# Two-layer trunk: pooling mixer, causal attention, gated convolutional feed-forward blocks

A Trainium2 kernel in Tile, and a series of changes to it. Each change is traced through the code, then its result is given.

The activations `X` stay in SBUF as eight channel-major tiles of 128 by 512; layer 0 runs a windowed-mean mixer and a feed-forward block, layer 1 causal attention and another feed-forward block. Most weights arrive by DMA in `wr` tiles and are split into a float32r high part (a `Copy` activation) and a low part (a vector subtraction), and `mm3` forms each of their products from three matmuls. In `ffn`, units 0 and 1 multiply the scaled but not yet normalised `X` held in `set1`, while `frame_rstd`, `on_all` and `blocks` prepare the normalised operands for the later units, most of which use a Strassen scheme. Tagged pools with few slots recycle weights, scratch and PSUM banks (two `P`, two `Q`, four `S`). Data dependencies order the engines, `manual_schedule` keeps the listed engines in code order, and `issue_after` queues instructions behind a given one on its engine.

## The inputs

The reference program's inputs, by name, type and shape:

~~~text
x: float32 [1, 512, 1024]
mix_norm: float32 [2, 1024]
ffn_norm: float32 [2, 1024]
pool_w: float32 [1, 4, 256, 256]
pool_b: float32 [1, 1024]
pool_scale: float32 [1, 1024]
attn_wqkv: float32 [1, 1024, 3072]
attn_q_norm: float32 [1, 64]
attn_k_norm: float32 [1, 64]
attn_rel_bias: float32 [1, 16, 513]
attn_wo: float32 [1, 1024, 1024]
ffn_w_gate: float32 [2, 1024, 2816]
ffn_w_val: float32 [2, 1024, 2816]
ffn_conv_w: float32 [2, 3, 2816]
ffn_conv_b: float32 [2, 2816]
ffn_w_out: float32 [2, 2816, 1024]
~~~

## The kernel

This version passes the check below.

~~~python
from contextlib import ExitStack, nullcontext
import concourse.bass as bass
import concourse.tile as tile
from concourse import mybir
from concourse._compat import with_exitstack
from concourse.masks import make_identity
F32 = mybir.dt.float32
F32R = mybir.dt.float32r
AF = mybir.ActivationFunctionType
OP = mybir.AluOpType
PSUM = bass.MemoryType.PSUM
P = 128
S = 512
D = 1024
KD = D // P
F = 2816
NF = F // P
H = 16
HD = 64
NPAIR = H // 2
TT = S // P
WINDOWS = (2, 4, 8, 16)
PADW = 16
BANDW = P + PADW
EPS = 1e-6
CLIP = 256
RLEN = 639
NEG = -1e30
HALF = S // 2
LINE, CONST = 512, 128
WARM = 15
BANKS = {"PQ": 2, "SS": 4}
LAG, LAGM = 2, 2
FE = (3.5, 19.5, 35.5)
FO = LAG + 6
CM = (2, 3)
KIND = "uuppp" + "s" * 17
OUT = ((0, 5), (5, 6), (11, 6), (17, 5))
GM = 6
WAIT, HOLD = 2, 3
C_MIXN = (0, 8)
C_FFNN = (16, 24)
C_PB, C_PS = 32, 40
C_CW = (48, 48 + 4 * NF)
C_QN = 48 + 8 * NF
C_KN = C_QN + 1
NCOL = C_KN + 1
@with_exitstack
def trunk(ctx: ExitStack, tc: tile.TileContext, xt, xT, cols, band, edge, poolw, gv, wout, wqk, wv, wo, rel, out):
    nc = tc.nc
    consts = ctx.enter_context(tc.tile_pool(name="consts", bufs=1))
    wp = ctx.enter_context(tc.tile_pool(name="wp", bufs=3))
    act = ctx.enter_context(tc.tile_pool(name="act", bufs=1))
    tmp = ctx.enter_context(tc.tile_pool(name="tmp", bufs=1))
    dram = ctx.enter_context(tc.tile_pool(name="dram", bufs=1, space=bass.MemoryType.DRAM))
    ps = ctx.enter_context(tc.tile_pool(name="ps", bufs=1, space=PSUM))
    X = [act.tile([P, S], F32, name=f"X{k}") for k in range(KD)]
    set1 = [act.tile([P, S], F32R, name=f"one{k}") for k in range(2 * KD)]
    two = [act.tile([P, 2 * S], F32R, name=f"two{k}") for k in range(KD)]
    set2 = [two[k // 2][:, k % 2 * S:(k % 2 + 1) * S] for k in range(2 * KD)]
    def psum(tag, name, bufs=2):
        return ps.tile([P, S], F32, name=name, tag=tag, bufs=bufs)
    tmp.tile([P, 32], F32, name="fill1")
    def g_tile(name):
        return tmp.tile([P, S], F32, name=name, tag="g", bufs=6)
    def split(raw, hi, lo, eng=None, eng_hi=None):
        if eng_hi:
            eng_hi.tensor_copy(hi, raw)
        else:
            nc.scalar.activation(hi, raw, AF.Copy)
        return (eng or nc.vector).tensor_sub(lo, raw, hi.bitcast(F32))
    def split_scaled(src, scale, hi, lo):
        nc.scalar.activation(hi, src, AF.Copy, scale=scale)
        nc.vector.scalar_tensor_tensor(lo, src, scale, hi.bitcast(F32), op0=OP.mult, op1=OP.subtract)
    def load_split(src, n, name, pool=None, eng=None, tag=(None, None), eng_hi=None):
        raw = wp.tile([P, 1024], F32, name=f"{name}_r", tag="wr")
        if pool:
            hi, lo = (pool.tile([P, n], F32R, name=f"{name}_{c}", tag=t, bufs=2 if t == "as" else 1) for c, t in zip("hl", tag))
        else:
            hi, lo = (wp.tile([P, 1024], F32R, name=f"{name}_{c}", tag=f"w{c}", bufs=2) for c in "hl")
        nc.sync.dma_start(raw[:, :n] if len(src.shape) == 2 else raw.rearrange("p (a b) -> p a b", a=src.shape[1]), src)
        split(raw[:, :n], hi[:, :n], lo[:, :n], eng, eng_hi)
        return hi, lo
    def mm3(o, sh, sl, mh, ml, first, last):
        yield nc.tensor.matmul(o, sh, mh, start=first, stop=False)
        yield nc.tensor.matmul(o, sh, ml, start=False, stop=False)
        yield nc.tensor.matmul(o, sl, mh, start=False, stop=last)
    def run(steps):
        step = None
        for step in steps:
            pass
        return step
    def rsqrt(a, y, t):
        nc.scalar.activation(t, a, AF.Ln)
        nc.scalar.activation(y, t, AF.Exp, scale=-0.5)
        nc.vector.scalar_tensor_tensor(t, y, -0.5, y, op0=OP.mult, op1=OP.mult)
        nc.vector.tensor_mul(t, t, a)
        return nc.vector.scalar_tensor_tensor(y, t, 1.5, y, op0=OP.add, op1=OP.mult)
    def small(name, n, tag="nw"):
        return tmp.tile([P, n], F32, name=name, tag=f"{tag}{n}", bufs=4)
    def sumsq(k, acc, name):
        sq = g_tile(f"{name}_sq{k}") if k else acc
        nc.scalar.activation(sq, X[k], AF.Square)
        if k:
            nc.gpsimd.tensor_add(acc, acc, sq)
    def frame_rstd(acc, name):
        st = psum("S", f"{name}_st", 4)
        for t in range(TT):
            nc.tensor.matmul(st[:, t:t + 1], acc[:, t * P:(t + 1) * P], ones, start=True, stop=True)
        a, y, t_ = (small(f"{name}_{c}", TT) for c in "ayt")
        nc.vector.tensor_scalar(a, st[:, :TT], 1.0 / D, EPS, op0=OP.mult, op1=OP.add)
        return y, rsqrt(a, y, t_)
    def on_all(y, name):
        rb = psum("S", f"{name}_rb", 4)
        for t in range(TT):
            nc.tensor.transpose(rb[:, t * P:(t + 1) * P], y[:, t:t + 1].to_broadcast([P, P]), ident)
        R = big.tile([P, S], F32, name=f"{name}_R")
        nc.vector.tensor_copy(R, rb)
        return R
    def first_weights(l, pool=None):
        return [load_split(gv[l, 0, i], 1024, f"gv{l}_0_{i}", pool, tag=(("bh", "bl"), ("as", "as"))[i]) for i in range(2)]
    def mixer(sp):
        nc.scalar.preload_act_table_set("natural_log_exp_and_others")
        XT = [sp.tile([P, D], F32, name=f"xt{t}") for t in range(TT)]
        bd = sp.tile([P, 4, BANDW], F32, name="bd")
        edg = sp.tile([PADW, 4, PADW], F32, name="edg")
        pwr = sp.tile([P, 4 * S], F32, name="pwr")
        rs = sp.tile([H, RLEN], F32, name="rs")
        nc.scalar.dma_start(edg, edge)
        for t in range(TT):
            nc.sync.dma_start(XT[t], xt[t])
            if t == 0:
                nc.sync.dma_start(bd, band)
        nc.sync.dma_start(col, cols)
        for z in range(2):
            nc.sync.dma_start(pwr[:, z * 1024:(z + 1) * 1024].rearrange("p (g n) -> p g n", g=2), poolw[:, 2 * z:2 * z + 2, :])
        raws = [wp.tile([P, 1024], F32, name=f"gv0_0_{i}_r", tag="wr") for i in range(2)]
        for i in range(2):
            nc.sync.dma_start(raws[i], gv[0, 0, i])
        for k in range(KD):
            nc.sync.dma_start(X[k], xT[:, k, :])
        nc.sync.dma_start(rs[:, :384], rel[:, CLIP + 1 - P:])
        nc.vector.memset(ones, 1.0)
        make_identity(nc, ident)
        warm = psum("S", "warm", 4)
        for i in range(WARM):
            nc.tensor.matmul(warm[:, :P], ident, ident, start=True, stop=True)
        bd0 = sp.tile([P, 4, S], F32R, name="bd0")
        bdr = sp.tile([P, 4, 3 * P], F32R, name="bdr")
        edl = sp.tile([P, 4, 2 * PADW], F32R, name="edl")[:, :, :PADW]
        nc.vector.memset(bd0[:, :, BANDW:].bitcast(F32), 0.0)
        nc.vector.memset(edl.bitcast(F32), 0.0)
        nc.vector.memset(bdr[:, :, :P].bitcast(F32), 0.0)
        nc.vector.memset(bdr[:, :, P + BANDW:].bitcast(F32), 0.0)
        ss = small("n0_s", TT + 1, "n0")
        a, y, t_ = (small(f"n0_{c}", TT) for c in "ayt")
        junk = [sp.tile([P, D], mybir.dt.bfloat16, name=f"junk{t}") for t in range(TT)]
        def squares(t, on_act, c=slice(0, D), at=None):
            o = ss[:, t:t + 1] if at is None else ss[:, at:at + 1]
            if on_act:
                nc.scalar.activation(junk[t][:, c], XT[t][:, c], AF.Square, scale=D ** -0.5, accum_out=o)
            else:
                nc.vector.tensor_tensor_reduce(out=junk[t][:, c], in0=XT[t][:, c], in1=XT[t][:, c], scale=1.0 / D, scalar=0.0,
                                               op0=OP.mult, op1=OP.add, accum_out=o)
        def hi(t, c=slice(0, D)):
            nc.scalar.activation(two[t][:, c], XT[t][:, c], AF.Copy, scale=y[:, t:t + 1])
        def lo(t):
            nc.vector.scalar_tensor_tensor(two[TT + t], XT[t], y[:, t:t + 1], two[t].bitcast(F32), op0=OP.mult, op1=OP.subtract)
        def eps(c):
            nc.vector.tensor_scalar(a[:, c], ss[:, c], EPS, None, op0=OP.add)
        halves = [slice(z * S, (z + 1) * S) for z in range(2)]
        squares(0, True, halves[0])
        squares(0, False, halves[1], TT)
        nc.vector.scalar_tensor_tensor(a[:, 0:1], ss[:, 0:1], EPS, ss[:, TT:TT + 1], op0=OP.add, op1=OP.add)
        nc.vector.tensor_copy(bd0[:, :, :BANDW], bd)
        rsqrt(a[:, 0:1], y[:, 0:1], t_[:, 0:1])
        nc.scalar.activation(bdr[:, :, P:P + BANDW], bd, AF.Copy)
        nc.gpsimd.tensor_add(edg, edg, bd[:PADW, :, :PADW])
        nc.gpsimd.tensor_copy(bd0[:PADW, :, :PADW], edg)
        nc.gpsimd.tensor_sub(edl[:PADW], edg, bd0[:PADW, :, :PADW].bitcast(F32))
        for c in halves:
            hi(0, c)
        squares(1, False)
        eps(slice(1, 2))
        lo(0)
        rsqrt(a[:, 1:2], y[:, 1:2], t_[:, 1:2])
        squares(2, True)
        squares(3, False)
        hi(1)
        eps(slice(2, TT))
        lo(1)
        rsqrt(a[:, 2:TT], y[:, 2:TT], t_[:, 2:TT])
        pw = [sp.tile([P, 4 * S], F32R, name=f"pw{c}") for c in "hl"]
        zs = [slice(z * 1024, (z + 1) * 1024) for z in range(2)]
        nc.scalar.activation(pw[0][:, zs[0]], pwr[:, zs[0]], AF.Copy)
        nc.vector.tensor_sub(pw[1][:, zs[0]], pwr[:, zs[0]], pw[0][:, zs[0]].bitcast(F32))
        for t in range(2, TT):
            hi(t)
            lo(t)
        for i in range(2):
            nc.sync.dma_start(XT[i], gv[0, 1, i])
        nc.scalar.activation(pw[0][:, zs[1]], pwr[:, zs[1]], AF.Copy)
        bs = consts.tile([P, KD], F32, name="bs")
        nc.vector.tensor_mul(bs, col[:, C_PB:C_PB + KD], col[:, C_PS:C_PS + KD])
        for k in range(4):
            nc.gpsimd.tensor_add(X[k], X[k], bs[:, k:k + 1].to_broadcast([P, S]))
        def bias(k):
            nc.scalar.activation(X[k], X[k], AF.Identity, bias=bs[:, k:k + 1])
        o = [psum("PQPQSSSS"[k], f"y{k}", 4 if k > 3 else 2) for k in range(KD)]
        def means(k, t, part):
            x = two[part * TT + t][:, k * P:(k + 1) * P]
            if t == 0:
                n = HALF if part else S
                nc.tensor.matmul(o[k][:, :n], x, bd0[:, k // 2, :n], start=part == 0, stop=False)
                if part:
                    nc.tensor.matmul(o[k][:, :PADW], two[0][:, k * P:(k + 1) * P], edl[:, k // 2, :], start=False, stop=False)
            else:
                u = min(t, 2) * P
                nc.tensor.matmul(o[k][:, u:u + HALF], x, bdr[:, k // 2, u + P - t * P:u + P - t * P + HALF], start=False,
                                 stop=t == TT - 1 and part == 1)
        for t, part in ((0, 0), (0, 1), (1, 0), (1, 1), (2, 0), (3, 0)):
            for k in range(KD):
                means(k, t, part)
        for k in range(0, KD, 4):
            for t in (2, 3):
                for j in range(k, k + 4):
                    means(j, t, 1)
        first = [[wp.tile([P, 1024], F32R, name=f"gv0_0_{i}_{c}", tag=f"w{c}", bufs=2) for c in "hl"] for i in range(2)]
        for k in range(KD):
            split_scaled(o[k], col[:, C_MIXN[0] + k:C_MIXN[0] + k + 1], set1[k], set1[KD + k])
            if k == 3:
                nc.vector.tensor_sub(pw[1][:, zs[1]], pwr[:, zs[1]], pw[0][:, zs[1]].bitcast(F32))
        for k in range(4, KD):
            bias(k)
        acc = g_tile("f0_acc")
        sq = [acc]
        def square(k):
            if k:
                sq.append(g_tile(f"f0_sq{k}"))
            nc.scalar.activation(sq[k], X[k], AF.Square)
            if 0 < k < 4:
                nc.gpsimd.tensor_add(acc, acc, sq[k])
        def parts_of(k):
            split_scaled(X[k], col[:, C_FFNN[0] + k:C_FFNN[0] + k + 1], set1[k], set1[KD + k])
        second = [(two[1 + 2 * i], two[5 + 2 * i]) for i in range(2)]
        for k in range(KD):
            g, j = divmod(k, 2)
            hi, lo = (w[:, g * S:(g + 1) * S].rearrange("p (c d) -> p c d", c=2) for w in pw)
            o_ = psum("PQPQSSSS"[k], f"po{k}", 4 if k > 3 else 2)
            for c in range(2):
                s = slice(j * P, (j + 1) * P)
                run(mm3(o_, hi[:, c, s], lo[:, c, s], set1[2 * g + c], set1[KD + 2 * g + c], c == 0, c == 1))
            nc.vector.scalar_tensor_tensor(X[k], o_, col[:, C_PS + k:C_PS + k + 1], X[k], op0=OP.mult, op1=OP.add)
            if k in (1, 2):
                split(raws[k - 1], *first[k - 1])
            if k:
                parts_of(k - 1)
            if k > 1:
                square(k - 2)
            if k == KD - 1:
                nc.scalar.activation(second[0][0], XT[0], AF.Copy)
        nc.vector.tensor_add(sq[4], sq[4], sq[5])
        parts_of(KD - 1)
        for k in (KD - 2, KD - 1):
            square(k)
        nc.scalar.activation(second[1][0], XT[1], AF.Copy)
        nc.vector.tensor_sub(second[0][1], XT[0], second[0][0].bitcast(F32))
        nc.vector.tensor_add(sq[6], sq[6], sq[7])
        nc.vector.tensor_add(sq[4], sq[4], sq[6])
        nc.vector.tensor_add(acc, acc, sq[4])
        nc.vector.tensor_sub(second[1][1], XT[1], second[1][0].bitcast(F32))
        nc.gpsimd.tensor_scalar(rs[:, :384], rs[:, :384], -1.0, None, op0=OP.mult)
        nc.gpsimd.tensor_copy(rs[:, 384:], rs[:, 383:384].to_broadcast([H, RLEN - 384]))
        nc.gpsimd.dma_start(rdram, rs)
        nc.gpsimd.tensor_scalar(gq[:, 0:1], col[:, C_QN:C_QN + 1], -0.125, None, op0=OP.mult)
        nc.gpsimd.tensor_copy(gq[:, 1:2], col[:, C_KN:C_KN + 1])
        return first, second, acc
    consts.tile([P, (LINE - CONST) // 4], F32, name="fill0")
    ident = consts.tile([P, P], F32, name="ident")
    col = consts.tile([P, NCOL], F32, name="col")
    ones = consts.tile([P, 1], F32, name="ones")
    gq = consts.tile([P, 2], F32, name="gq")
    rdram = dram.tile([H, RLEN], F32, name="rdram")
    ET = mybir.EngineType
    with tc.tile_pool(name="start", bufs=1) as sp, tc.manual_schedule(engines={ET.PE, ET.DVE, ET.Activation, ET.Pool, ET.SP}):
        first, second, acc0 = mixer(sp)
    def prepare(XS, c, name):
        acc = g_tile(f"{name}_acc")
        for k in range(KD):
            split_scaled(X[k], col[:, c + k:c + k + 1], XS[k], XS[KD + k])
        for k in range(KD):
            sumsq(k, acc, name)
        return acc
    def ffn(l, first, pool, acc, summed=None):
        U = [tuple(pool.tile([P, S], F32R, name=f"u{j}{c}") for c in "hl") for j in range(2 * GM - KD)]
        U += [(set1[j], set1[KD + j]) for j in range(KD)]
        slot = {f: U[f - b + GM * (g % 2)] for g, (b, n) in enumerate(OUT) for f in range(b, b + n)}
        slots = [set2[c * KD:(c + 1) * KD] + [pool.tile([P, S], F32R, name=f"h{c}{j}") for j in range(KD)] for c in range(2)]
        ring = iter("wwb" * NF * 2)
        def raw_tile(name, src, n=1024):
            raw = wp.tile([P, 1024], F32, name=f"{name}_r", tag="wr")
            nc.sync.dma_start(raw[:, :n], src)
            return raw
        def out_tile(name, c):
            return pool.tile([P, GM * P], F32R, name=name, tag=f"o{c}", bufs=2)
        def sum_tile(name):
            return pool.tile([P, 1024], F32R, name=name, tag="as", bufs=2).bitcast(F32)
        def parts(raw, n, name, out_=False, later=False):
            if out_:
                hi, lo = (out_tile(f"{name}_{c}", c) for c in "hl")
            elif next(ring) == "w":
                hi, lo = (wp.tile([P, 1024], F32R, name=f"{name}_{c}", tag=f"w{c}", bufs=2) for c in "hl")
            else:
                hi, lo = (pool.tile([P, 1024], F32R, name=f"{name}_{c}", tag=f"b{c}", bufs=1) for c in "hl")
            if later:
                nc.scalar.activation(hi[:, :n], raw[:, :n], AF.Copy)
                return hi, lo, lambda: nc.vector.tensor_sub(lo[:, :n], raw[:, :n], hi[:, :n].bitcast(F32))
            split(raw[:, :n], hi[:, :n], lo[:, :n])
            return hi, lo
        def weights(f, i):
            return parts(raw_tile(f"gv{l}_{f}_{i}", gv[l, f, i]), 1024, f"gv{l}_{f}_{i}")
        def hidden(f, a, finish):
            cw = [col[:, C_CW[l] + 4 * f + j:C_CW[l] + 4 * f + j + 1] for j in range(4)]
            c = g_tile(f"c{f}")
            nc.scalar.activation(c, a, AF.Identity, scale=cw[2], bias=cw[3])
            for j in range(1, 3):
                nc.vector.scalar_tensor_tensor(c[:, j:], a[:, :S - j], cw[2 - j], c[:, j:], op0=OP.mult, op1=OP.add)
            silu = nc.scalar.activation(c, c, AF.Silu)
            if l == 0 and f == NF - 1:
                with tc.issue_after(silu.ins):
                    nc.scalar.preload_act_table_set("natural_log_exp_and_others")
            finish(c)
            split(c, *slot[f])
        def early():
            o, w, at = {}, {}, 0
            n = KIND.count("u")
            units = [(f, k, i) for f in range(n) for k in range(KD) for i in range(2)]
            if l == 0:
                units[2 * KD:] = [(1, k, i) for i in range(2) for k in range(KD)]
            for at, (f, k, i) in enumerate(units):
                if f not in w:
                    if f == 1 and l == 0:
                        w[f] = second
                    else:
                        with tc.issue_after(summed.ins) if f else nullcontext():
                            w[f] = [weights(f, i) if f else first[i] for i in range(2)]
                    if f == 0 and l == 0:
                        next(ring), next(ring)
                    for j in range(2):
                        o[f, j] = psum("PQ"[j], f"gv{l}_{f}_{j}")
                if at == (19, 12)[l]:
                    with tc.high_priority():
                        y, known = frame_rstd(acc, f"f{l}")
                if at == 16 and l == 0:
                    ready[2] = [weights(2, 0)]
                if at == (22, 16)[l]:
                    with tc.high_priority():
                        R = on_all(y, f"f{l}")
                    if l == 0:
                        hi, lo, later = parts(raw_tile(f"gv{l}_2_1", gv[l, 2, 1]), 1024, f"gv{l}_2_1", later=True)
                        ready[2].append((hi, lo))
                    h, made = blocks(R, {KD: later} if l == 0 else {})
                hi, lo = w[f][i]
                s = slice(k * P, (k + 1) * P)
                run(mm3(o[f, i], hi[:, s], lo[:, s], set1[k], set1[KD + k], k == 0, k == KD - 1))
            for f in range(n):
                a = pool.tile([P, S], F32, name=f"a{f}", tag="a", bufs=2)
                with tc.issue_after(made.ins):
                    nc.vector.tensor_mul(a, o[f, 0], R)
                def finish(c):
                    nc.vector.tensor_mul(c, c, R)
                    nc.vector.tensor_mul(c, o[f, 1], c)
                hidden(f, a, finish)
            return h, known, made
        B, ready = {}, {}
        def blocks(R, also):
            h = [x[:, z * S:(z + 1) * S] for x in (sum_tile("ha"), sum_tile("hb")) for z in range(2)]
            h += [out_tile(f"h{c}{z}", c).bitcast(F32)[:, :S] for z in range(2) for c in "hl"]
            with tc.high_priority(), tc.manual_schedule(engines={mybir.EngineType.DVE}):
                for k in range(KD + 2):
                    if k in also:
                        also[k]()
                    if k < KD:
                        nc.vector.scalar_tensor_tensor(h[k], X[k], col[:, C_FFNN[l] + k:C_FFNN[l] + k + 1], R, op0=OP.mult, op1=OP.mult)
                    if k > 1:
                        made = whole(h[k - 2], (k - 2) % 4, (k - 2) // 4, (("b11", "b12"), ("b21", "b22"))[(k - 2) // 4])
            return h, made
        def mixed(h, i):
            (b11, b12), (b21, b22) = ((x[:, :HALF], x[:, HALF:]) for x in (h[i], h[i + 4]))
            t12, t34 = g_tile(f"t12_{i}"), g_tile(f"t34_{i}")
            t1, t2, t3, t4 = t12[:, :HALF], t12[:, HALF:], t34[:, :HALF], t34[:, HALF:]
            nc.vector.tensor_sub(t1, b12, b11)
            nc.vector.tensor_sub(t2, b22, t1)
            nc.vector.tensor_sub(t3, b22, b12)
            nc.vector.tensor_sub(t4, b21, t2)
            whole(t12, i, 2, ("t1", "t2"))
            whole(t34, i, 3, ("t3", "t4"))
        def whole(raw, i, j, names):
            hl = [slots[c][4 * i + j] for c in range(2)]
            made = split(raw, *hl)
            for z, name in enumerate(names):
                B[i, name] = [x[:, z * HALF:(z + 1) * HALF] for x in hl]
            return made
        def plain(f):
            o = []
            for i in range(2):
                with tc.issue_after(made.ins) if l == 0 and f < 4 else nullcontext():
                    hi, lo = ready[f][i] if f in ready else weights(f, i)
                o.append(psum("S", f"gv{l}_{f}_{i}", 4))
                for k in range(KD):
                    s = slice(k * P, (k + 1) * P)
                    mm = run(mm3(o[i], hi[:, s], lo[:, s], *(slots[c][4 * (k % 4) + k // 4] for c in range(2)), k == 0, k == KD - 1))
                    if k % 2 and k < KD - 1:
                        yield mm
                if i == 0:
                    yield mm
            hidden(f, o[0], lambda c: nc.vector.tensor_mul(c, o[1], c))
            yield mm
        def strassen(f):
            g, v = (raw_tile(f"gv{l}_{f}_{i}", gv[l, f, i]) for i in range(2))
            sa, sb = (sum_tile(f"s{x}{f}") for x in "ab")
            a11, a12, a21, a22, s1, s2, s4, s3 = (x[:, z * S:(z + 1) * S] for x in (g, v, sa, sb) for z in range(2))
            nc.vector.tensor_add(s1, a21, a22)
            nc.vector.tensor_sub(s2, s1, a11)
            nc.vector.tensor_sub(s3, a11, a21)
            nc.vector.tensor_sub(s4, a12, s2)
            def product(hl, z, name):
                nonlocal mm
                hi, lo = hl
                tag = next(banks)
                o = psum(tag, f"st{l}_{f}_{name}", 4 if tag == "S" else 2)[:, :HALF]
                for i in range(4):
                    c = slice((4 * z + i) * P, (4 * z + i + 1) * P)
                    mm = run(mm3(o, hi[:, c], lo[:, c], *B[i, name], i == 0, i == 3))
                return o
            mm, banks = None, iter("SPSSPSS" if KIND[f - 1] == "s" else "PPSSSSS")
            a = pool.tile([P, S], F32, name=f"a{f}", tag="a", bufs=2)
            x, y, val = g_tile(f"x{f}"), g_tile(f"y{f}"), g_tile(f"v{f}")
            x1, x5, y6, y5 = x[:, :HALF], x[:, HALF:], y[:, :HALF], y[:, HALF:]
            w = parts(g, 1024, f"g1_{f}")
            nc.scalar.activation(x1, product(w, 0, "b11"), AF.Copy)
            yield mm
            nc.vector.tensor_add(a[:, :HALF], x1, product(w, 1, "b21"))
            yield mm
            w = parts(sa, 1024, f"g2_{f}")
            nc.scalar.activation(x5, product(w, 0, "t1"), AF.Copy)
            yield mm
            nc.vector.tensor_add(y6, x1, product(w, 1, "t2"))
            nc.vector.tensor_add(y5, y6, x5)
            yield mm
            w = parts(sb, 1024, f"g3_{f}")
            nc.vector.tensor_add(a[:, HALF:], y5, product(w, 0, "b22"))
            yield mm
            o = product(w, 1, "t3")[:, None, :].to_broadcast([P, 2, HALF])
            nc.vector.tensor_add(val.rearrange("p (h s) -> p h s", h=2), y.rearrange("p (h s) -> p h s", h=2), o)
            w = parts(a22, 512, f"g4_{f}")
            yield mm
            nc.vector.tensor_add(val[:, :HALF], val[:, :HALF], product(w, 0, "t4"))
            hidden(f, a, lambda c: nc.vector.tensor_mul(c, val, c))
            yield mm
        def output(g):
            b, m = OUT[g]
            n = m * P
            for d in range(KD):
                w = parts(raw_tile(f"wo{l}_{g}_{d}", wout[l, d, :, b * P:(b + m) * P], n), n, f"ow{l}_{g}_{d}", True)
                o = psum("Q", f"out{l}_{g}_{d}")
                for i in range(m):
                    s = slice(i * P, (i + 1) * P)
                    yield from mm3(o, w[0][:, s], w[1][:, s], *slot[b + i], i == 0, i == m - 1)
                for fs in (slice(0, S),) if l == 0 or g < len(OUT) - 1 or d < KD - 1 else (slice(0, HALF), slice(HALF, S)):
                    nc.vector.tensor_add(X[d][:, fs], o[:, fs], X[d][:, fs])
                    if l == 1 and g == len(OUT) - 1:
                        nc.sync.dma_start(out[d * P:(d + 1) * P, fs], X[d][:, fs])
        with tc.manual_schedule(engines={mybir.EngineType.PE}):
            h, known, made = early()
            queue, left, n = [], 0, 0
            for g, (b, m) in enumerate(OUT):
                steps = {"s": 7, "p": 8, "u": 0}
                points = sum(steps[KIND[f]] for f in range(b, b + m))
                hold = HOLD * 3 * OUT[g - 1][1] if g == len(OUT) - 1 else 0
                todo, at = left, 0
                for f in range(b, b + m):
                    if KIND[f] == "u":
                        continue
                    for mm in (strassen if KIND[f] == "s" else plain)(f):
                        at += 1
                        if n in range(3, 20, 5):
                            with tc.issue_after(made.ins):
                                mixed(h, n // 5)
                        n += 1
                        if at > WAIT:
                            due = (todo - hold) * (at - WAIT) // (points - WAIT)
                            while todo - left < due:
                                next(queue[0])
                                left -= 1
                if g:
                    run(queue.pop(0))
                queue.append(output(g))
                left = KD * 3 * m
            run(queue.pop(0))
    def attention():
        XS = set2
        acc = prepare(XS, C_MIXN[1], "n1")
        O2 = {}
        PT = [[[big.tile([P, 2, 2 * m + 2, P], F32R, name=f"pt{b}{m}{c}") for c in "hl"] for m in range(2)]
              for b in range(2)]
        for b in range(2):
            for m in range(2):
                for c in range(2):
                    nc.gpsimd.memset(PT[b][m][c][:, 0, 2 * m + 1, :].bitcast(F32), 0.0)
        KL = [[big.tile([P, S], F32R, name=f"kl{b}{e}") for e in range(2)] for b in range(2)]
        for b in range(2):
            for e in range(2):
                nc.gpsimd.memset(KL[b][e][(1 - e) * HD:(2 - e) * HD].bitcast(F32), 0.0)
        BT = [big.tile([P, S], F32, name=f"B{b}") for b in range(2)]
        for b in range(2):
            nc.gpsimd.memset(BT[b][:HD, :HD], -NEG)
        V = {}
        def products(ov, w, name, eng=None, evict=None):
            for kk in range(4):
                hi, lo = load_split(w[kk], 1024, f"{name}_{kk}", eng=eng)
                for c, t in [(c, t) for c in range(2) for t in range(TT)] if kk < 3 else [(c, t) for t in range(TT) for c in range(2)]:
                    k = 2 * kk + c
                    s = slice(c * S, (c + 1) * S)
                    q = slice(t * P, (t + 1) * P)
                    yield from mm3(ov[t], XS[k][:, q], XS[KD + k][:, q], hi[:, s], lo[:, s], k == 0, k == KD - 1)
                    if kk == 3 and c and evict:
                        evict(t)
        def project(c, banks="PQ"):
            nonlocal rcol
            ov = [psum(banks[t // 2], f"qk{c}_{t}", BANKS[banks]) for t in range(TT)]
            ss, a, y, t_ = (small(f"qk{c}_{v}", 8 * TT) for v in "sayt")
            s3, a3, y3 = (v.rearrange("p (t h) -> p t h", t=TT) for v in (ss, a, y))
            def squares(t):
                sq = g_tile(f"zs{c}_{t}")
                nc.scalar.activation(sq, Z[c, t].rearrange("p h d -> p (h d)"), AF.Square)
                nc.vector.tensor_reduce(s3[:, t, :], sq.rearrange("p (h d) -> p h d", d=HD), axis=mybir.AxisListType.X, op=OP.add)
            def evict(t):
                Z[c, t] = z = big.tile([P, 8, HD], F32, name=f"z{c}_{t}", tag="z", bufs=8)
                flat = z.rearrange("p h d -> p (h d)")
                if t % 2:
                    nc.vector.tensor_copy(flat, ov[t])
                else:
                    nc.scalar.activation(flat, ov[t], AF.Copy)
                late.append(lambda: squares(t))
            yield from products(ov, wqk[c], f"wqk{c}", nc.gpsimd if c else None, evict)
            if c == 0:
                rcol = frame_rstd(acc, "n1")[0]
                nc.vector.scalar_tensor_tensor(r2, rcol, 1.0 / HD, rcol, op0=OP.mult, op1=OP.mult)
            def norms():
                nc.vector.tensor_mul(a3, s3, r2[:, :, None].to_broadcast([P, TT, 8]))
                nc.vector.tensor_scalar(a, a, EPS, None, op0=OP.add)
                rsqrt(a, y, t_)
                nc.vector.tensor_mul(y3, y3, rcol[:, :, None].to_broadcast([P, TT, 8]))
                for t in range(TT):
                    nc.gpsimd.tensor_mul(Z[c, t], Z[c, t], y3[:, t, :, None].to_broadcast([P, 8, HD]))
            late.append(norms)
        def values(half, banks):
            ov = [psum(banks[t // 2], f"v{half}_{t}", BANKS[banks]) for t in range(TT)]
            def evict(t):
                for hh in range(2):
                    V[t, 2 * half + hh] = vt = set1[(t * 2 + half) * 2 + hh].rearrange("p (h a d) -> p h a d", h=4, a=2)
                    v4 = ov[t][:, hh * 256:(hh + 1) * 256].rearrange("p (h d) -> p h d", d=HD)
                    for e in range(2):
                        split_scaled(v4[:, e::2, :], rcol[:, t:t + 1], vt[:, e::2, e, :], vt[:, e::2, 1 - e, :])
            yield from products(ov, wv[half], f"wv{half}", evict=evict)
        def output(ps_, after=None):
            p0, p1 = ps_[0], ps_[-1] + 1
            n = (p1 - p0) * P
            for d in range(KD):
                nd = D // n
                if d % nd == 0:
                    hi, lo = load_split(wo[d:d + nd, :, p0 * P:p1 * P].rearrange("d p m -> p d m"), D, f"wo{d}_{p0}", eng=nc.gpsimd if p0 < 6 else None, eng_hi=nc.gpsimd if p0 < 6 else None)
                o = psum("PQ"[d % 2], f"wo{d}_{p0}")
                for p in ps_:
                    s = slice(d % nd * n + (p - p0) * P, d % nd * n + (p - p0 + 1) * P)
                    yield from mm3(o, hi[:, s], lo[:, s], XS[p], XS[KD + p], p == p0, p == p1 - 1)
                nc.vector.tensor_add(X[d], o, X[d])
                if after:
                    after(d)
        def outputs():
            yield from output(range(4))
            yield from output((4, 5))
        def channel_major(p, i):
            zt = psum("S", f"zt{p}_{i}", 4)
            for t in range(TT):
                j = 4 * i + 2 * (p % 2)
                nc.tensor.transpose(zt[:, t * P:(t + 1) * P], Z[p // 2, t][:, j:j + 2, :].rearrange("p h d -> p (h d)"), ident)
            zh, z2 = (big.tile([P, S], F32R, name=f"z{c}{p}_{i}", tag="zqk", bufs=8) for c in "h2")
            zl = None if i else g_tile(f"zl{p}_{i}")
            if i:
                nc.scalar.activation(zh, zt, AF.Copy, scale=gq[:, i:i + 1])
                for e in range(2):
                    hs = slice(e * HD, (e + 1) * HD)
                    nc.vector.scalar_tensor_tensor(KL[p % 2][e][hs], zt[hs], gq[hs, i:i + 1], zh[hs].bitcast(F32), op0=OP.mult, op1=OP.subtract)
            else:
                split_scaled(zt, gq[:, i:i + 1], zh, zl)
            nc.gpsimd.tensor_copy(z2[HD:], zh[HD:].bitcast(F32))
            moves = [(z2[:HD], (z2 if i else zl)[HD:]), (zh[HD:], (zh if i else zl)[:HD])]
            for o, x in moves:
                nc.sync.dma_start(o.bitcast(F32), x if x.dtype == F32 else x.bitcast(F32))
            QK[p, i] = (zh, z2)
        def scores(h, t):
            p, e = divmod(h, 2)
            q, k, kl = QK[p, 0][e], QK[p, 1][e], KL[p % 2][e]
            if t == 0:
                base = rdram[h, :]
                for r, n in ((0, S - HD), (HD, S)):
                    nc.sync.dma_start(BT[h % 2][r:r + HD, S - n:], bass.AP(tensor=base.tensor, offset=base.offset + HD, ap=[[1, HD], [1, n]]))
            n = (t + 1) * P
            nw = max(n, 256)
            sc = psum("S", f"sc{h}_{t}", 4)
            nc.tensor.matmul(sc[:, :nw], q[:, t * P:n], k[:, :nw], start=True, stop=False)
            nc.tensor.matmul(sc[:, :nw], q[:, t * P:n], kl[:, :nw], start=False, stop=True)
            SM[h, t] = s_ = big.tile([P, S], F32, name=f"sb{h}_{t}", tag="sb", bufs=4)
            mx = tmp.tile([P, 3], F32, name=f"mx{h}_{t}", tag="mx", bufs=4)
            nc.vector.tensor_tensor_reduce(out=s_[:, :n], in0=sc[:, :n], in1=BT[h % 2][:, :n][:, ::-1], scale=1.0,
                                           scalar=3e38, op0=OP.add, op1=OP.min, accum_out=mx[:, 0:1])
            nc.scalar.activation(s_[:, :n], s_[:, :n], AF.Exp, scale=-1.0, bias=mx[:, 0:1], accum_out=mx[:, 1:2])
            nc.vector.reciprocal(mx[:, 2:3], mx[:, 1:2])
            nc.scalar.activation(s_[:, :n], s_[:, :n], AF.Copy, scale=mx[:, 2:3])
        def turn(h, t):
            n = (t + 1) * P
            s_ = SM.pop((h, t))
            tp = psum("S", f"tp{h}_{t}", 4)
            for j in range(t + 1):
                nc.tensor.transpose(tp[:, j * P:(j + 1) * P], s_[:, j * P:(j + 1) * P], ident)
            ph, pl = (x[:, t % 2, :t + 1, :].rearrange("p j q -> p (j q)") for x in PT[h % 2][t // 2])
            split(tp[:, :n], ph, pl)
        def mix(h, m):
            p, e = divmod(h, 2)
            hs = slice(e * HD, (e + 1) * HD)
            fs = slice(256 * m, 256 * (m + 1))
            oo = psum("S", f"oo{h}_{m}", 4)
            if p not in O2:
                O2[p] = big.tile([P, S], F32, name=f"o2_{p}", tag="o2", bufs=4)
            for j in range(2 * m + 2):
                vv = V[j, h // 4][:, h % 4].rearrange("p a d -> p (a d)")
                for c in range(2):
                    nc.tensor.matmul(oo[:, :256], vv, PT[e][m][c][:, :, j, :],
                                     start=j == 0 and c == 0, stop=j == 2 * m + 1 and c == 1)
            ob = g_tile(f"ob{h}_{m}")
            other = slice(HD - e * HD, 2 * HD - e * HD)
            nc.scalar.activation(ob[hs, :256], oo[other, :256], AF.Copy)
            nc.vector.tensor_add(O2[p][hs, fs], oo[hs, :256], ob[hs, :256])
        Z, QK, SM = {}, {}, {}
        rcol, r2, late = None, small("r2", TT), []
        run(project(0, "SS"))
        while late:
            late.pop(0)()
        run(values(0, "PQ"))
        for i in range(2):
            channel_major(0, i)
        run(values(1, "SS"))
        tiles_ = [(h, t) for h in range(H) for t in range(TT)]
        nb = len(tiles_)
        fillers = [(project(1), 96, -3, FE[0]), (project(2), 96, FE[0], FE[1]), (project(3), 96, FE[1], FE[2]), (outputs(), 144, FE[2], nb + FO)]
        with tc.manual_schedule(engines={mybir.EngineType.PE}):
            cur, done, kept = 0, 0, 0
            def fill(upto):
                nonlocal cur, done
                while cur < len(fillers):
                    g, n, a, b = fillers[cur]
                    due = n * (upto - a) / (b - a)
                    while done < min(due, n):
                        next(g)
                        done += 1
                    if upto < b:
                        return
                    run(g)
                    cur, done = cur + 1, 0
            fill(0)
            for i in range(nb + LAG + LAGM):
                steps = []
                if i < nb:
                    steps.append(lambda: scores(*tiles_[i]))
                if i % 8 in CM and i // 8 + 1 < NPAIR:
                    steps.append(lambda: channel_major(i // 8 + 1, CM.index(i % 8)))
                j = i - LAG
                if 0 <= j < nb:
                    steps.append(lambda: turn(*tiles_[j]))
                j2 = j - LAGM
                if 0 <= j2 < nb and j2 % 2:
                    steps.append(lambda: mix(tiles_[j2][0], tiles_[j2][1] // 2))
                for x, step in enumerate(steps):
                    step()
                    if late and x < 2:
                        late.pop(0)()
                    fill(i + (x + 1) / len(steps))
                while 8 * kept + 7 <= j2 and (cur == 3 or cur == 2 and done >= 24 * (kept // 2 + 1)):
                    split(O2[kept], XS[kept], XS[KD + kept])
                    kept += 1
            fill(nb + FO)
        assert kept == NPAIR
        return lambda after: output((6, 7), after)
    def last_pairs(rest, c, name):
        def parts_of(k):
            split_scaled(X[k], col[:, c + k:c + k + 1], set1[k], set1[KD + k])
        with tc.manual_schedule(engines={mybir.EngineType.DVE}):
            run(rest(lambda d: d and parts_of(d - 1)))
            parts_of(KD - 1)
            acc = g_tile(f"{name}_acc")
            for k in range(KD):
                sq = g_tile(f"{name}_sq{k}") if k else acc
                nc.scalar.activation(sq, X[k], AF.Square)
                if k:
                    summed = nc.vector.tensor_add(acc, acc, sq)
        return acc, summed
    with tc.tile_pool(name="b0", bufs=1) as big:
        ffn(0, first, big, acc0)
    with tc.tile_pool(name="ba", bufs=1) as big:
        rest = attention()
    with tc.tile_pool(name="b1", bufs=1) as big:
        first = first_weights(1, big)
        ffn(1, first, big, *last_pairs(rest, C_FFNN[1], "f1"))
def kernel(x, mix_norm, ffn_norm, pool_w, pool_b, pool_scale, attn_wqkv, attn_q_norm, attn_k_norm,
           attn_rel_bias, attn_wo, ffn_w_gate, ffn_w_val, ffn_conv_w, ffn_conv_b, ffn_w_out):
    import numpy as np
    import concourse.bacc as bacc
    from concourse.bass_utils import run_bass_kernel_spmd
    def tiles(v):
        return np.asarray(v).reshape(-1, P).T
    def chunks(w, ko, mo):
        w = np.asarray(w)
        kk, m = w.shape
        return w.reshape(kk // P, P, m // mo, mo).transpose(2, 1, 0, 3).reshape(m // mo, P, (kk // P) * mo)
    xt = np.asarray(x)[0].reshape(TT, P, D)
    lag = np.arange(P + PADW)[None, :] - np.arange(P)[:, None]
    band = np.stack([((lag >= 0) & (lag < w)) / w - (lag == 0) for w in WINDOWS], 1).astype(np.float32)
    i, j = np.arange(PADW)[:, None], np.arange(PADW)[None, :]
    edge = np.stack([np.where((i <= j) & (j < w - 1), 1.0 / (j + 1) - 1.0 / w, 0.0) for w in WINDOWS], 1).astype(np.float32)
    xT = np.asarray(x)[0].T.reshape(KD, P, S).transpose(1, 0, 2)
    cols = [tiles(mix_norm[0]), tiles(mix_norm[1]), tiles(ffn_norm[0]), tiles(ffn_norm[1]),
            tiles(pool_b[0]), tiles(pool_scale[0])]
    for l in range(2):
        per = [np.asarray(ffn_conv_w[l][j]).reshape(NF, P) for j in range(3)] + [np.asarray(ffn_conv_b[l]).reshape(NF, P)]
        cols.append(np.stack(per, 0).transpose(2, 1, 0).reshape(P, 4 * NF))
    cols += [np.concatenate([np.asarray(v[0])] * 2)[:, None] for v in (attn_q_norm, attn_k_norm)]
    poolw = np.asarray(pool_w)[0].reshape(4, 2, P, 256).transpose(2, 0, 1, 3).reshape(P, 4, 512)
    gv = np.stack([np.stack([chunks(ffn_w_gate[l], D, P), chunks(ffn_w_val[l], D, P)], 1) for l in range(2)])
    wout = np.stack([chunks(ffn_w_out[l], F, P) for l in range(2)])
    wqkv = np.asarray(attn_wqkv)[0]
    wqk = wqkv[:, :2 * D].reshape(4, 2, P, 2, 4, 256).transpose(4, 0, 2, 1, 3, 5).reshape(4, 4, P, 2 * S)
    wv = wqkv[:, 2 * D:].reshape(4, 2, P, 2, S).transpose(3, 0, 2, 1, 4).reshape(2, 4, P, 2 * S)
    wo = chunks(np.asarray(attn_wo)[0], D, P)
    rel = np.asarray(attn_rel_bias)[0]
    arrays = {"xt": xt, "xT": xT, "cols": np.concatenate(cols, 1), "band": band, "edge": edge, "poolw": poolw, "gv": gv, "wout": wout,
              "wqk": wqk, "wv": wv, "wo": wo, "rel": rel}
    arrays = {k: np.ascontiguousarray(v) for k, v in arrays.items()}
    nc = bacc.Bacc("TRN2", target_bir_lowering=False, num_devices=1)
    args = [nc.dram_tensor(k, v.shape, mybir.dt.from_np(v.dtype), kind="ExternalInput").ap() for k, v in arrays.items()]
    res = nc.dram_tensor("outT", (D, S), F32, kind="ExternalOutput").ap()
    with tile.TileContext(nc, schedule_with_timeline_sim=True) as tc:
        trunk(tc, *args, res)
    r = run_bass_kernel_spmd(nc, [arrays], core_ids=[0])
    return np.ascontiguousarray(r.results[0]["outT"].T)[None]
~~~

## The check

Each version is built for the chip and then run in the instruction-level simulator with its race detector on. The run must end, and the outputs must be finite and agree with the reference within bounds. A version can fail by a data race (a PSUM bank conflict among them), a semaphore race, a deadlock, NaN or inf, wrong values, a read of memory that it has not written, or a refusal by the build. The simulator fills memory that was never written with NaN and refuses most reads of bytes that still belong to an earlier tile. Tile gives a tile its slot at its first write; tiles of one tag take their slots in the order in which the code first writes them, while other ready work may be reordered; a deadlock over slots is found when the kernel is built.

## Change 1, to the kernel above

~~~diff
--- before.py
+++ after.py
@@ -335,25 +335,26 @@
             o, w, at = {}, {}, 0
             n = KIND.count("u")
             units = [(f, k, i) for f in range(n) for k in range(KD) for i in range(2)]
-            if l == 0:
-                units[2 * KD:] = [(1, k, i) for i in range(2) for k in range(KD)]
+            units[2 * KD:] = [(1, k, i) for i in range(2) for k in range(KD)]
             for at, (f, k, i) in enumerate(units):
                 if f not in w:
                     if f == 1 and l == 0:
                         w[f] = second
                     else:
-                        with tc.issue_after(summed.ins) if f else nullcontext():
-                            w[f] = [weights(f, i) if f else first[i] for i in range(2)]
+                        w[f] = []
+                        for j in range(2):
+                            with tc.issue_after((known if j else summed).ins) if f else nullcontext():
+                                w[f].append(weights(f, j) if f else first[j])
                     if f == 0 and l == 0:
                         next(ring), next(ring)
                     for j in range(2):
                         o[f, j] = psum("PQ"[j], f"gv{l}_{f}_{j}")
-                if at == (19, 12)[l]:
+                if at == (19, 14)[l]:
                     with tc.high_priority():
                         y, known = frame_rstd(acc, f"f{l}")
                 if at == 16 and l == 0:
                     ready[2] = [weights(2, 0)]
-                if at == (22, 16)[l]:
+                if at == (22, 18)[l]:
                     with tc.high_priority():
                         R = on_all(y, f"f{l}")
                     if l == 0:
@@ -404,7 +405,7 @@
         def plain(f):
             o = []
             for i in range(2):
-                with tc.issue_after(made.ins) if l == 0 and f < 4 else nullcontext():
+                with tc.issue_after((known if l and f == 2 and i == 0 else made).ins) if f < 4 else nullcontext():
                     hi, lo = ready[f][i] if f in ready else weights(f, i)
                 o.append(psum("S", f"gv{l}_{f}_{i}", 4))
                 for k in range(KD):
@@ -567,10 +568,16 @@
         def output(ps_, after=None):
             p0, p1 = ps_[0], ps_[-1] + 1
             n = (p1 - p0) * P
+            nd = D // n
+            w = {}
+            def load(d):
+                eng = nc.gpsimd if p0 < 6 else None
+                w[d] = load_split(wo[d:d + nd, :, p0 * P:p1 * P].rearrange("d p m -> p d m"), D, f"wo{d}_{p0}", eng=eng, eng_hi=eng)
             for d in range(KD):
-                nd = D // n
                 if d % nd == 0:
-                    hi, lo = load_split(wo[d:d + nd, :, p0 * P:p1 * P].rearrange("d p m -> p d m"), D, f"wo{d}_{p0}", eng=nc.gpsimd if p0 < 6 else None, eng_hi=nc.gpsimd if p0 < 6 else None)
+                    if d not in w:
+                        load(d)
+                    hi, lo = w[d]
                 o = psum("PQ"[d % 2], f"wo{d}_{p0}")
                 for p in ps_:
                     s = slice(d % nd * n + (p - p0) * P, d % nd * n + (p - p0 + 1) * P)
@@ -578,6 +585,8 @@
                 nc.vector.tensor_add(X[d], o, X[d])
                 if after:
                     after(d)
+                    if d == 1:
+                        load(nd)
         def outputs():
             yield from output(range(4))
             yield from output((4, 5))
@@ -696,15 +705,26 @@
     def last_pairs(rest, c, name):
         def parts_of(k):
             split_scaled(X[k], col[:, c + k:c + k + 1], set1[k], set1[KD + k])
+        sq = []
+        def square(k):
+            sq.append(big.tile([P, S], F32, name=f"{name}_sq{k}", tag="a", bufs=2) if k > 5 else g_tile(f"{name}_sq{k}"))
+            nc.scalar.activation(sq[k], X[k], AF.Square)
+        def add(k):
+            return nc.vector.tensor_add(sq[0], sq[0], sq[k])
+        def behind(d):
+            if d:
+                parts_of(d - 1)
+            if 1 < d < KD - 1:
+                square(d - 2)
         with tc.manual_schedule(engines={mybir.EngineType.DVE}):
-            run(rest(lambda d: d and parts_of(d - 1)))
+            run(rest(behind))
+            add(1)
             parts_of(KD - 1)
-            acc = g_tile(f"{name}_acc")
-            for k in range(KD):
-                sq = g_tile(f"{name}_sq{k}") if k else acc
-                nc.scalar.activation(sq, X[k], AF.Square)
-                if k:
-                    summed = nc.vector.tensor_add(acc, acc, sq)
+            for k in range(KD - 3, KD):
+                square(k)
+            for k in range(2, KD):
+                summed = add(k)
+        acc = sq[0]
         return acc, summed
     with tc.tile_pool(name="b0", bufs=1) as big:
         ffn(0, first, big, acc0)
~~~

It reorders layer 1's second-unit products, gates weight splits on `known`, `summed` or `made`, moves `frame_rstd` and `on_all` later, prefetches `wo`, and squares `X` earlier in `last_pairs`. Two things are to be checked: whether the eight squares get slots in tags `g` and `a` without waiting on a later `add`, and whether every `issue_after` target is defined and free of dependence on the splits it gates.

`square(k)` uses `g_tile` for k = 0 to 5 and `tag="a", bufs=2` for k = 6 and 7. Tag `g` has six slots and `a` has two, so eight squares fill eight slots. Earlier `g` tiles belong to attention, and `ffn` first writes `a` behind `made`. No square needs `add(2)` to `add(7)`, which stand after `square(7)`, to free anything. `behind` squares `X[d-2]` after its last addition. The early `load(nd)` reuses the `wh` and `wl` slots of `wo4_4`, whose last products are queued by `fill(nb + FO)` before `attention` returns.

In layer 1 `frame_rstd` runs at unit 14 and `blocks` at unit 18, so `known` exists when f = 1 starts at unit 16, and `made` exists before any `plain`. Layer 0 takes `second` there and never evaluates its `summed=None`. `summed` is `add(7)` and reads only squares. `known` needs `acc` and units 0 to 13, which read `first`. `made` needs `R`, whose transposes follow units 16 and 17; both read `w[1][0]`, gated on `summed` alone. `gv1_1_1` is first read at unit 24, and `plain` splits only after `early`. No target waits on a split that it gates.

Verdict: it passes the check.

Result: the version passed the check.

## Change 2, to the kernel above

~~~diff
--- before.py
+++ after.py
@@ -342,8 +342,7 @@
                     if f == 1 and l == 0:
                         w[f] = second
                     else:
-                        with tc.issue_after(summed.ins) if f else nullcontext():
-                            w[f] = [weights(f, i) if f else first[i] for i in range(2)]
+                        w[f] = [first[i] if f == 0 else weights(f, i) for i in range(2)]
                     if f == 0 and l == 0:
                         next(ring), next(ring)
                     for j in range(2):
~~~

It drops the `issue_after(summed.ins)` around the loads and splits of layer 1's second-unit weights in `early`, leaving their place in the queues to the scheduler. Two things are to be checked: whether the `gv1_1_*` tiles take `wr`, `wh` and `wl` slots only after the `wo` tiles' readers finish, and whether their vector subtractions can precede the fixed vector order of `last_pairs` without a circular wait.

In code order `wr` (three slots) is written by `gv1_0_0`, `gv1_0_1`, `wo0_6`, `wo4_6`, `gv1_1_0`, `gv1_1_1`, and `wh`/`wl` (two slots each) by the last four; the parts of `first` live in `bh`, `bl` and `as`. First writes within a tag keep this order, so a `gv1_1_*` tile never takes a slot ahead of `wo4_6`. A raw slot is freed by its `Copy` and `tensor_sub`. The parts of `gv1_1_0` follow `wo0_6` after the products of d = 0 to 3, and those of `gv1_1_1` follow `wo4_6` after d = 4 to 7.

The `wo4_6` subtraction stands in the vector order at d = 4, behind the addition into `X[3]`, and by `wl` order both `gv1_1_*` subtractions come later. The d = 3 products need `wo0_6`, split earlier. The d = 7 products need `wo4_6` and a `Q` bank, of which there are two; theirs was freed by the addition into `X[3]`. Everything awaited is already ahead on the vector queue. `frame_rstd` at unit 12 and `on_all` at unit 16 precede every f = 1 product, so neither needs these weights. No circle closes.

Verdict: it passes the check.

Result: the version passed the check.

## Change 3, on top of change 1

~~~diff
--- before.py
+++ after.py
@@ -335,7 +335,8 @@
             o, w, at = {}, {}, 0
             n = KIND.count("u")
             units = [(f, k, i) for f in range(n) for k in range(KD) for i in range(2)]
-            units[2 * KD:] = [(1, k, i) for i in range(2) for k in range(KD)]
+            if l == 0:
+                units[2 * KD:] = [(1, k, i) for i in range(2) for k in range(KD)]
             for at, (f, k, i) in enumerate(units):
                 if f not in w:
                     if f == 1 and l == 0:
~~~

It limits the reordering of the second unit's products to layer 0, so layer 1 again alternates gate and value products for each `k`. Two things are to be checked: whether `known`, which gates the `gv1_1_1` split, depends on no tensor-engine work queued behind the first value product, and whether the alternating accumulation groups `o[1, 0]` and `o[1, 1]` stay in separate PSUM banks.

Layer 1's units now run `(1, 0, 0)` at 16, `(1, 0, 1)` at 17, and so on. The value weights `gv1_1_1` are thus first read at unit 17 instead of 24, and their subtraction is queued behind `known`. `frame_rstd` is emitted at unit 14, before that unit's product, so of `early` its four matmuls follow only units 0 to 13, which read `first` and `set1`. `known` is the last vector step of `rsqrt` on that result. `on_all`'s transposes come at unit 18, behind the first value product, but they read `y` and `known` does not read them. The `wl` slot comes from `wo4_6`, whose products precede `summed`. Unit 17 can therefore start, and unit 18 after it.

`psum` makes tiles of 512 fp32, which is 2 KiB. The page "PSUM — Partial Sum Buffer" of the Trainium skill gives that as one bank, and limits what a first matmul clears to its own bank. `o[0, 0]` and `o[1, 0]` hold the two `P` banks, `o[0, 1]` and `o[1, 1]` the two `Q` banks, and `st` and the transposes use `S`. Each alternating group starts once, at k = 0, in a bank of its own.

Verdict: it passes the check.

Result: the version passed the check.

## Change 4, to the kernel above

~~~diff
--- before.py
+++ after.py
@@ -576,8 +576,6 @@
                     s = slice(d % nd * n + (p - p0) * P, d % nd * n + (p - p0 + 1) * P)
                     yield from mm3(o, hi[:, s], lo[:, s], XS[p], XS[KD + p], p == p0, p == p1 - 1)
                 nc.vector.tensor_add(X[d], o, X[d])
-                if after:
-                    after(d)
         def outputs():
             yield from output(range(4))
             yield from output((4, 5))
@@ -612,7 +610,7 @@
             sc = psum("S", f"sc{h}_{t}", 4)
             nc.tensor.matmul(sc[:, :nw], q[:, t * P:n], k[:, :nw], start=True, stop=False)
             nc.tensor.matmul(sc[:, :nw], q[:, t * P:n], kl[:, :nw], start=False, stop=True)
-            SM[h, t] = s_ = big.tile([P, S], F32, name=f"sb{h}_{t}", tag="sb", bufs=4)
+            SM[h, t] = s_ = big.tile([P, n], F32, name=f"sb{h}_{t}", tag=f"sb{t}")
             mx = tmp.tile([P, 3], F32, name=f"mx{h}_{t}", tag="mx", bufs=4)
             nc.vector.tensor_tensor_reduce(out=s_[:, :n], in0=sc[:, :n], in1=BT[h % 2][:, :n][:, ::-1], scale=1.0,
                                            scalar=3e38, op0=OP.add, op1=OP.min, accum_out=mx[:, 0:1])
~~~

It removes the `after(d)` call from attention's `output` and replaces the four-slot `sb` score tiles with one tile of width `n` per `t`, tagged `sb{t}`. Two things are to be checked: whether every `set1` part holds layer 1's scaled `X` before `ffn` multiplies by it, and whether `turn` has read each `sb{t}` tile before the next head's `scores` needs that slot.

`values` makes each `V[t, 2 * half + hh]` a view of `set1[(t * 2 + half) * 2 + hh]`, indices 0 to 15, so attention leaves value projections in all sixteen tiles. Layer 1's scaled `X` reaches them only through `parts_of(k)`. `last_pairs` hands `lambda d: d and parts_of(d - 1)` to `output` for k = 0 to 6 and itself calls only `parts_of(KD - 1)`. `output` now ignores `after`, so only `set1[7]` and `set1[15]` are rewritten.

`early` still runs `mm3` over `set1[k], set1[KD + k]` for all eight k. For k = 0 to 6, which is 896 of 1024 channels, gate and value weights multiply attention's `V`. Those bytes are written and finite, so nothing is refused. `blocks` reads `X` itself, but hidden units 0 and 1 are wrong, and `output(0)` adds their 256 channels into every `X[d]`, which goes to `out`.

The `sb{t}` slots hold: `scores(h, t)` runs at step 4h + t, `turn` two steps later, and the next head needs the slot at four. Width `n` covers every column `turn` reads. The output is wrong through `set1`.

Verdict: it gives wrong values.

Result: the version gave wrong values.

~~~text
output 0 (1, 512, 1024): relative error 1.859e-01 (under 2e-2 is asked for); farthest at (0, 508, 776): 3.382796287536621 for -9.310918807983398
~~~

## Change 5, on top of change 1

~~~diff
--- before.py
+++ after.py
@@ -341,10 +341,7 @@
                     if f == 1 and l == 0:
                         w[f] = second
                     else:
-                        w[f] = []
-                        for j in range(2):
-                            with tc.issue_after((known if j else summed).ins) if f else nullcontext():
-                                w[f].append(weights(f, j) if f else first[j])
+                        w[f] = [first[i] if f == 0 else weights(f, i) for i in range(2)]
                     if f == 0 and l == 0:
                         next(ring), next(ring)
                     for j in range(2):
@@ -405,7 +402,7 @@
         def plain(f):
             o = []
             for i in range(2):
-                with tc.issue_after((known if l and f == 2 and i == 0 else made).ins) if f < 4 else nullcontext():
+                with tc.issue_after(made.ins) if l == 0 and f < 4 else nullcontext():
                     hi, lo = ready[f][i] if f in ready else weights(f, i)
                 o.append(psum("S", f"gv{l}_{f}_{i}", 4))
                 for k in range(KD):
~~~

It removes the `known` and `summed` gates from layer 1's second-unit weight splits and the `known` and `made` gates from layer 1's `plain` splits. Two things are to be checked: whether ungated splits can wait for `wr`, `wh`/`wl` or `bh`/`bl` slots without blocking vector work that frees them, and whether `frame_rstd`, `on_all` and `blocks` can still complete in the fixed tensor-engine order.

`ring` deals "wwb", so `wh`/`wl` (two slots) go to `wo0_6`, `wo4_6`, `gv1_1_0`, `gv1_1_1`, `gv1_2_1`, `gv1_3_0`, and `bh`/`bl` (one slot) to `gv1_0_0`, `gv1_2_0`, `gv1_3_1`. A low part gets its slot at its own subtraction, so that subtraction is placed only behind the former owner's reading matmuls and the vector work feeding them. For `gv1_1_0` these are the d = 0 to 3 products, for `gv1_1_1` d = 4 to 7, for `gv1_2_0` those up to unit 14, for `gv1_2_1` up to unit 23, for `gv1_3_0` up to unit 31. The three `wr` slots fill in code order, so a later raw never shuts out an earlier one.

On the tensor engine units 0 to 15 and `frame_rstd` at unit 14 need `first`, `set1` and `acc`. Units 16 and 17 both read `gv1_1_0`, which waits for neither `y` nor `R`. `on_all` follows at 18. `blocks` takes the two `as` slots that unit 15 freed and four `oh`/`ol` slots unused so far in this pool. `plain` products come after `early`, so all three complete.

Verdict: it passes the check.

Result: the version passed the check.
